# A change to a kernel

A Trainium2 kernel in raw Bass. Each change is traced through the code before it is run; then its result is given, and at the end why.

## The inputs

From the reference program:

~~~python
D_MODEL = 2048
BATCH = 1
SEQ = 256
DEPTH = 1
HEAD_DIM = 128
N_SB_HEADS = 8
N_NSA_HEADS = 8
N_NSA_KV = 2
NSA_GROUP = N_NSA_HEADS // N_NSA_KV
SB_WIDTH = N_SB_HEADS * HEAD_DIM
NSA_WIDTH = N_NSA_HEADS * HEAD_DIM
KV_WIDTH = N_NSA_KV * HEAD_DIM
MIX_WIDTH = SB_WIDTH + NSA_WIDTH
N_GATES = 3 * N_NSA_HEADS
IN_SPLITS = (SB_WIDTH, SB_WIDTH, SB_WIDTH, NSA_WIDTH, KV_WIDTH, KV_WIDTH, KV_WIDTH, KV_WIDTH, KV_WIDTH, KV_WIDTH, N_GATES)
IN_COLS = sum(IN_SPLITS)
Q_BLOCK = 128
CMP_BLOCK = 32
CMP_STRIDE = 16
CMP_HIDDEN = 256
SEL_BLOCK = 64
N_SELECT = 16
SEL_Q_CHUNK = 32
WINDOW = 512
N_BUCKETS = 32
MAX_DISTANCE = 128
PEER_HEADS = 8
PEER_N_KEYS = 128
PEER_N_EXPERTS = PEER_N_KEYS * PEER_N_KEYS
PEER_D_KEY = 256
PEER_TOPK = 16
PEER_TOKEN_CHUNK = 128
EPS = 1e-6
NEG = -1e30
BIG = 1e30
kernel_name = 'hybrid_sb_nsa_peer_layer'
_drawn_inputs = setup_inputs
def setup_inputs(seed: int = 0) -> dict:
    key = jax.random.key(seed)
    ks = jax.random.split(key, 19)
    f32 = jnp.float32
    L = DEPTH
    def nrm(k, shape, scale):
        return jax.random.normal(k, shape, f32) * scale
    def gain(k, shape):
        return 1.0 + 0.02 * jax.random.normal(k, shape, f32)
    return {
        'x': nrm(ks[0], (BATCH, SEQ, D_MODEL), 1.0),
        'norm1_g': gain(ks[1], (L, D_MODEL)),
        'w_in': nrm(ks[2], (L, D_MODEL, IN_COLS), D_MODEL ** -0.5),
        'cmp_pe': nrm(ks[3], (L, CMP_BLOCK, HEAD_DIM), 0.2),
        'cmp_k_w1': nrm(ks[4], (L, CMP_BLOCK * HEAD_DIM, CMP_HIDDEN), (CMP_BLOCK * HEAD_DIM) ** -0.5),
        'cmp_k_w2': nrm(ks[5], (L, CMP_HIDDEN, HEAD_DIM), CMP_HIDDEN ** -0.5),
        'cmp_v_w1': nrm(ks[6], (L, CMP_BLOCK * HEAD_DIM, CMP_HIDDEN), (CMP_BLOCK * HEAD_DIM) ** -0.5),
        'cmp_v_w2': nrm(ks[7], (L, CMP_HIDDEN, HEAD_DIM), CMP_HIDDEN ** -0.5),
        'q_norm_g': gain(ks[8], (L, HEAD_DIM)),
        'k_norm_g': gain(ks[9], (L, HEAD_DIM)),
        'rel_bias_table': nrm(ks[10], (N_BUCKETS, N_NSA_HEADS), 0.5),
        'sb_out_g': gain(ks[11], (L, SB_WIDTH)),
        'nsa_out_g': gain(ks[12], (L, NSA_WIDTH)),
        'w_out': nrm(ks[13], (L, MIX_WIDTH, D_MODEL), MIX_WIDTH ** -0.5),
        'norm2_g': gain(ks[14], (L, D_MODEL)),
        'peer_w_query': nrm(ks[15], (L, D_MODEL, PEER_HEADS * PEER_D_KEY), D_MODEL ** -0.5),
        'peer_sub_keys': nrm(ks[16], (L, PEER_HEADS, 2, PEER_N_KEYS, PEER_D_KEY // 2), (PEER_D_KEY // 2) ** -0.5),
        'peer_expert_u': nrm(ks[17], (L, PEER_N_EXPERTS, D_MODEL), D_MODEL ** -0.5),
        'peer_expert_v': nrm(ks[18], (L, PEER_N_EXPERTS, D_MODEL), 0.5),
    }
def setup_inputs(seed=0):
    import zlib
    import numpy as np
    out = dict(_drawn_inputs(seed))
    spreads = {}
    factors = {'q_norm_g': 3.388,
     'k_norm_g': 3.317,
     'sb_out_g': 28.928,
     'nsa_out_g': 29.453,
     'norm2_g': 16.037}
    for name, (base, spread) in spreads.items():
        noise = np.random.default_rng([zlib.crc32(name.encode()), seed]).standard_normal(out[name].shape)
        drawn = base * np.exp(spread * noise) if base else spread * noise
        out[name] = jnp.asarray(drawn.astype(out[name].dtype))
    for name, factor in factors.items():
        out[name] = (out[name] * factor).astype(out[name].dtype)
    return out
~~~

## The kernel

This version passes the check below. Parts that the changes do not touch are left out, as marked.

~~~python
from contextlib import ExitStack
import numpy as np
import concourse.bass as bass
from concourse import mybir
ALU = mybir.AluOpType
ACT = mybir.ActivationFunctionType
F32 = mybir.dt.float32
F32R = mybir.dt.float32r
U32 = mybir.dt.uint32
AX_X = mybir.AxisListType.X
P = 128
T = 256
# ... lines 13 to 16 left out
NH = 8
# ... lines 18 to 27 left out
TOPK = 16
# ... lines 29 to 37 left out
STEP = 1024
# ... lines 39 to 78 left out
HEADS = TT * NH
# ... lines 80 to 94 left out
PICKS = HEADS * TOPK
# ... lines 96 to 99 left out
        return [p for p in (2 * (k - 4), 2 * (k - 4) + 1) if 0 <= p < 10]
    return [k] if k < 10 else []
RING = 8
EARLY, EARLY_ROWS = 6, 12
OLD_HT = 4
U_WIDE = 84
NARROW = (2, 3, 0, 1, 6, 7)
WEIGHED = 2
V_ROW = 1280
# ... lines 109 to 122 stand in the diff
        return RING - EARLY + m % EARLY
    return (m - EARLY_ROWS) % RING if m < U_WIDE else NARROW[(m - U_WIDE) % len(NARROW)]
def before_in_place(m):
    return max((f for f in range(m) if u_place(f) == u_place(m)), default=-1)
def uses_of_place(m):
    return sum(u_place(f) == u_place(m) for f in range(m + 1))
def v_place(k):
    return k % V_FIRST_PLACES if k < V_BESIDE else (k - V_BESIDE) % V_PLACES
def v_before(k):
    return max((f for f in range(k) if v_place(f) == v_place(k)), default=-1)
def v_uses(k):
    return sum(v_place(f) == v_place(k) for f in range(k + 1))
def v_until(m):
    return max(0, m - V_FROM + 1) * 3 // 7
def v_at(m):
    return range(v_until(m - 1), v_until(m))
# ... lines 139 to 146 stand in the diff
    dist = np.maximum(T - np.arange(BIAS_W), 0)
    exact = N_BUCKETS // 2
    ratio = np.log(np.maximum(dist, 1).astype(np.float32) / np.float32(exact)) / np.float32(np.log(MAX_DISTANCE / exact))
    large = np.minimum(exact + (ratio * (N_BUCKETS - exact)).astype(np.int32), N_BUCKETS - 1)
    bucket = np.where(dist < exact, dist, large)
    return (np.arange(N_BUCKETS)[:, None] == bucket[None, :]).astype(np.float32)
def layer(nc, x, norm1_g, w_in, cmp_pe, cmp_k_w1, cmp_k_w2, cmp_v_w1, cmp_v_w2, q_norm_g, k_norm_g,
          rel_bias_table, sb_out_g, nsa_out_g, w_out, norm2_g, peer_w_query, peer_sub_keys,
          peer_expert_u, peer_expert_v, onehot, out):
    with ExitStack() as ctx:
        at_sbuf = {}
        def sb(name, shape, dt=F32):
            at_sbuf[name] = (nc.sbuf_base + 31) // 32 * 32
            return ctx.enter_context(nc.sbuf_tensor(name, shape, dt))
        sems = {}
        def sem(name):
            if name not in sems:
                sems[name] = ctx.enter_context(nc.semaphore(name))
            return sems[name]
# ... lines 166 to 174 left out
        ident = sb("ident", [P, P])
        iota = sb("iota", [P, P])
        gain_cols = sb("gain_cols", [P, G_ALL])
        pick_row = sb("pick_row", [P, PICKS], U32)
        pick_exp = sb("pick_exp", [P, PICKS])
        pick_dot = sb("pick_dot", [P, PICKS])
        pick_keys = sb("pick_keys", [P, 2, PICKS])
        picks_t = sb("picks_t", [P, 3, P])
        pick_act = sb("pick_act", [P, PICKS])
        pick_w = sb("pick_w", [P, PICKS])
        exp_sum = sb("exp_sum", [P, HEADS])
        diag = sb("diag", [P, DIAGS, P])
        small = sb("small", [P, 320])
        ps = ctx.enter_context(nc.psum_tensor("ps", [P, 8, 512], F32))
        psf = ps[:, :, :].rearrange("p b n -> p (b n)")
# ... lines 190 to 238 left out
        neg_tri, neg_ones, before = part(P), part(P), part(P)
# ... lines 240 to 261 left out
        ring = [part(D) for _ in range(2)]
        ring_rest = part(STEP)
# ... lines 264 to 274 left out
        head_ab = part(2 * TOPK).bitcast(U32).rearrange("p (s k) -> p s k", s=2)
        head_abf = part(2 * TOPK).rearrange("p (s k) -> p s k", s=2)
        A_X1T = BIG - KC * T - RAW * STEP
        assert at_big[0] <= A_X1T
        x1t = part(KC * T, A_X1T).rearrange("p (k n) -> p k n", k=KC)
        ahead = part(RAW * STEP).rearrange("p (s n) -> p s n", s=RAW)
        assert at_sbuf["raw"] == at_sbuf["big"] + 4 * BIG and at_sbuf["split_hi"] == at_sbuf["raw"] + 4 * RAW * STEP
        dense0 = nc.alloc_sbuf_tensor_at("dense0", [P, NKEYS, P], F32, offset=at_sbuf["big"] + 4 * A_X1T)
        dense1 = part(NKEYS * P, A_PROJ).rearrange("p (a t) -> p a t", a=NKEYS)
# ... lines 284 to 291 stand in the diff
        out_rows = out.rearrange("b (t p) d -> p (b t) d", p=P)
        win_k = w_in[0].rearrange("(k p) n -> p k n", p=P)
        wout_k = w_out[0].rearrange("(k p) n -> p k n", p=P)
        wq_k = peer_w_query[0].rearrange("(k p) n -> p k n", p=P)
        u_table, v_table = peer_expert_u[0], peer_expert_v[0]
        raw_loaded = [sem(f"raw_loaded{i}") for i in range(RAW)]
        cmp_loaded = {n: sem(f"cmp_loaded_{n}") for n in CMP_PLACES if n[:3] != "raw"}
        hi_done, split_done, split_free = sem("hi_done"), sem("split_done"), sem("split_free")
        acc_free = sem("acc_free")
# ... lines 301 to 303 left out
        v_gathered = [sem(f"v_gathered{i}") for i in range(V_PLACES)]
        dense_loaded = [sem(f"dense_loaded{i}") for i in range(DENSE_PLACES)]
        head_step, dotted, added, pe_added = sem("head_step"), sem("dotted"), sem("added"), sem("pe_added")
        token_made, group_moved, dense_used = sem("token_made"), sem("group_moved"), sem("dense_used")
# ... lines 308 to 317 left out
        def query_place(n):
# ... lines 319 to 321 left out
            if k == "rest":
                return ring_rest
# ... lines 324 to 326 left out
        def query_here(eng, n):
            eng.wait_ge(query_loaded[query_name(n)], 16 * sum(query_name(m) == query_name(n) for m in range(n + 1)))
# ... lines 329 to 331 left out
        def v_row(k):
            o = (v_place(k) + V_FIRST_PLACES) % V_PLACES
# ... lines 334 to 361 left out
        def _(sp):
            def load(slot, src, shape=None):
                dst = raw[:, slot, :]
                if shape:
                    dst = dst[:, 0:shape[0] * shape[1]].rearrange("p (a b) -> p a b", a=shape[0])
# ... lines 367 to 385 left out
            for src, row, n in ((norm2_g[0], G_NORM2, 16), (sb_out_g[0], G_MIX, 8),
                                (nsa_out_g[0], G_MIX + 8, 8), (q_norm_g[0], G_Q, 1), (k_norm_g[0], G_K, 1)):
                sp.dma_start(gain_rows[row:row + n, :], src.rearrange("(a n) -> a n", n=P)).then_inc(sem("gains_loaded"), 16)
# ... lines 389 to 395 left out
            for v, w2 in enumerate((cmp_k_w2, cmp_v_w2)):
# ... lines 397 to 407 left out
            def load_cmp(s):
                place, signal, _ = cmp_place(s)
# ... lines 410 to 432 left out
            for p, (c, n) in enumerate(OUT_ORDER):
# ... lines 434 to 440 left out
                if p == 9:
                    sp.wait_ge(sem("nsa_out"), 1)
                    sp.dma_start(SK, peer_sub_keys[0].rearrange("h s n d -> n (h s) d")).then_inc(sem("keys_loaded"), 16)
                    sp.dma_start(gain_row2, norm2_g.broadcast_to([P, D])).then_inc(sem("gain_row_loaded"), 16)
            for n in range(QUERY_CYCLED, QUERY_STEPS):
# ... lines 446 to 448 left out
                elif m in (RAW, RAW + 2):
                    sp.wait_ge(split_free, SP_END + SPLIT - (m == RAW))
                elif m >= QUERY_CYCLE:
                    sp.wait_ge(query_used, used_count(n - QUERY_CYCLE))
                elif m >= 2 * RAW:
# ... lines 454 to 456 left out
            sp.wait_ge(dotted, PICKS)
            for a in range(NKEYS):
                if a == DENSE_EARLY:
                    sp.wait_ge(token_made, TT * P)
                if a >= DENSE_PLACES:
                    sp.wait_ge(dense_used, a - DENSE_PLACES + 1)
                sp.dma_start(dense_rows[:, a % DENSE_PLACES, :], dense_src[:, a, V_ROW:D]).then_inc(dense_loaded[a % DENSE_PLACES], 16)
# ... lines 464 to 467 left out
            for t, w in enumerate((V_DENSE, V_DENSE - CHUNK)):
# ... lines 469 to 472 left out
        def _(pool):
            made = sem("constants")
            pool.memset(ident[:], 0.0).then_inc(made, 1)
# ... lines 476 to 479 left out
            pool.iota(iota[:], pattern=[[1, P]], base=0, channel_multiplier=0, allow_small_or_imprecise_dtypes=True).then_inc(made, 1)
            pool.memset(minus_half, -0.5).then_inc(made, 1)
            pool.wait_ge(made, 7)
            pool.affine_select(out=ident[:], in_=ident[:], compare_op=ALU.not_equal, fill=1.0, base=0,
# ... lines 484 to 490 left out
            def power(n, v):
                pool.wait_ge(sem("mean_square"), n)
                pool.tensor_tensor(v, v, minus_half[0:v.shape[0], 0:v.shape[1]], ALU.pow).then_inc(sem("inverse_rms"), 1)
            power(1, x_rstd)
            pool.wait_ge(sem("bias_rows"), 1)
            pool.dma_start(bias_dram[:, :, 0:BIAS_W], ROWB.unsqueeze(1).broadcast_to([NH, SHIFTS, BIAS_W])).then_inc(sem("bias_stored"), 16)
# ... lines 497 to 503 left out
            pool.wait_ge(sem("sb_products"), SB_PRODUCTS + SB_TURNED)
            for v in range(2):
                pool.memset(PROJ[:, v, 0:CMP_BLOCK * 64], 0.0).then_inc(sem("blocks_cleared"), 1)
            power(3, nrstd[:, TT * NH:24])
            power(4, rstd[:, 0:TT])
            power(5, krstd[0:NC])
            power(6, rstd[:, TT:2 * TT])
            power(7, rstd[:, 0:1])
            def v_gather(k):
# ... lines 513 to 522 stand in the diff
            for m in range(PICKS):
                if m in (0, 8):
                    pool.wait_ge(sem("first_rows"), m // 8 + 1)
                elif m % TOPK == 0:
                    pool.wait_ge(head_step, (m // TOPK + 1) * HEAD_OPS)
                if m == 0:
                    pool.wait_ge(split_free, SP_END + SPLIT)
                if m == EARLY - 1:
                    pool.wait_ge(sem("rows_gained"), TT * W_CHUNKS)
# ... lines 532 to 534 left out
                if f >= 0:
                    pool.wait_ge(dotted, f + 1)
                elif u_place(m) < RING - EARLY:
# ... lines 538 to 542 left out
            for k in range(V_BESIDE, PICKS):
                v_gather(k)
        @block.scalar
        def _(act):
# ... lines 547 to 554 left out
            def hi_steps(uses0, n0, a, b):
                for s in range(a, b):
                    loaded_at(s % RAW, uses0 + (s // RAW + 1))
                    act.wait_ge(split_free, n0 + s + 1)
                    act.activation(split_hi[:, s % SPLIT, :], raw[:, s % RAW, :], ACT.Copy).then_inc(hi_done, 1)
            def turned_hi(use, gain0, k0=0, k1=KC):
                for k in range(k0, k1):
# ... lines 562 to 564 left out
                    act.activation(ht[:, k, 0:T], psf[:, o:o + T], ACT.Copy,
                                   scale=gain_cols[:, gain0 + k:gain0 + k + 1]).then_inc(sem("ht_hi"), 1)
            def squares(src, dst):
                act.activation(XN[:, 1, 0:src.shape[1]], src, ACT.Square, accum_out=dst).then_inc(sem("act_squares"), 1)
            def scale_rows(n, src, a=0, b=D, r=1):
                act.wait_ge(sem("inverse_rms"), n)
                act.activation(XN[:, 1, a:b], src[:, 1, a:b], ACT.Copy, scale=rstd[:, r:r + 1]).then_inc(sem("rows_normed"), 1)
# ... lines 572 to 574 left out
            link(act.activation(gain_cols[:, 0:KC], psf[:, 0:KC], ACT.Copy))
# ... lines 576 to 578 left out
            act.activation(split_hi[:, 0, 0:CHUNK], raw[:, 0, 0:CHUNK], ACT.Copy).then_inc(sem("first_hi"), 1)
            act.activation(split_hi[:, 0, CHUNK:STEP], raw[:, 0, CHUNK:STEP], ACT.Copy).then_inc(hi_done, 1)
# ... lines 581 to 593 left out
            act.activation(gain_cols[:, KC:G_ALL], ps[:, 6, KC:G_ALL], ACT.Copy).then_inc(sem("gains_ready"), 1)
# ... lines 595 to 597 left out
            for n in range(BESIDE_STEPS):
                g = FIRST_BESIDE * STEPS_PER_CHUNK + n
                if n >= SPLIT:
                    loaded(act, g % RAW, RAW_IN + g)
                    act.wait_ge(split_free, SP_IN + g + 1)
                    act.activation(split_hi[:, g % SPLIT, :], raw[:, g % RAW, :], ACT.Copy).then_inc(hi_done, 1)
                b = n // 12
                if n % 12 == 1:
                    act.wait_ge(sem("sb_products"), SB_PRODUCTS * b + SB_TURNED)
                    act.activation(QKT[:, :, 0:T], ps[:, 4:8, 0:T], ACT.Copy, scale=SCALE).then_inc(sem("sb_acts"), 1)
# ... lines 608 to 610 left out
                if n % 12 == 4:
                    act.wait_ge(sem("sb_acts"), SB_ACTS * b + SB_ABS)
                    act.activation(T1f, T1f, ACT.Exp, scale=-1.0).then_inc(sem("sb_acts"), 1)
                if n % 12 == 5:
                    act.wait_ge(sem("sb_acts"), SB_ACTS * b + SB_EXP_ABS)
                    act.activation(T1f, T1f, ACT.Ln, bias=1.0).then_inc(sem("sb_acts"), 1)
# ... lines 617 to 620 left out
            for s in range(TAIL_STEPS):
                act.wait_ge(split_free, SP_TAIL + s + 1)
                act.activation(split_hi[:, s, 0:TAIL_K * N_GATES], tail_raw[:, s * TAIL_K * N_GATES:(s + 1) * TAIL_K * N_GATES], ACT.Copy).then_inc(hi_done, 1)
            act.wait_ge(split_free, SP_OUT + 2)
            act.activation(GATES_T, ps[0:N_GATES, 2, 0:T], ACT.Copy).then_inc(sem("gates_ready"), 1)
            def q_out(b):
                act.wait_ge(sem("q_turned"), b + 1)
                act.activation(QT.rearrange("p h n -> p (h n)")[:, b * 1024:(b + 1) * 1024], psf[:, 0:2 * 512], ACT.Copy,
                               scale=gain_cols[:, G_Q:G_Q + 1]).then_inc(sem("q_ready"), 1)
# ... lines 630 to 632 left out
            for t in range(TT):
                v = slice(t * N_GATES, (t + 1) * N_GATES)
                act.activation(gates[:, v], ps[:, 2, T + t * N_GATES:T + (t + 1) * N_GATES], ACT.Exp,
                               scale=x_minus[:, t:t + 1]).then_inc(sem("gate_exp"), 1)
# ... lines 637 to 643 left out
            def round_exp(r):
                act.wait_ge(sem("ns_shifted"), r + 1)
                for t in range(TT):
                    v = T1r[:, r % 4, t * P:(1 + 2 * t) * P]
                    act.activation(v, v, ACT.Exp, bias=round_low[:, r % 4, t:t + 1], scale=-1.0,
                                   accum_out=round_sum[:, r, t:t + 1]).then_inc(sem("ns_exp"), 1)
            def round_turned(r):
# ... lines 651 to 653 left out
                act.activation(T2r[:, r % 4, :], ps[:, 2 + r % 2, 0:3 * P], ACT.Copy).then_inc(sem("ns_pt"), 1)
            def slc_out(r):
                act.wait_ge(sem("ns_pv"), r + 1)
                act.wait_ge(sem("ns_coef"), r // 2 + 1)
                for t in range(TT):
                    act.activation(MIX[:, t, 1024 + r * HD:1024 + (r + 1) * HD], ps[:, 4, t * P:(t + 1) * P],
                                   ACT.Copy, scale=round_coef[:, r, t:t + 1]).then_inc(sem("slc_out"), 1)
# ... lines 661 to 667 left out
            act.activation(HGT.rearrange("p f n -> p (f n)"), ps[:, 7, CMP_HIDDEN:2 * CMP_HIDDEN], ACT.Copy).then_inc(sem("cmp_acts"), 1)
            round_exp(0)
            for i in range(ROUNDS + 1):
# ... lines 671 to 676 left out
                if i == 4:
                    act.wait_ge(sem("cmp_vectors"), CMP_SHIFTED)
                    act.activation(cmp_p, cmp_p, ACT.Exp, scale=-1.0).then_inc(sem("cmp_acts"), 1)
                if i in (6, 8, 10, 12):
                    j = (i - 6) // 2
                    act.wait_ge(sem("cmp_products"), CMP_P_TURNED + 2 * j)
                    act.activation(PCT[0:NC, 4 * j:4 * j + 4, :].rearrange("p b n -> p (b n)"), ps[0:NC, 7, :], ACT.Copy).then_inc(sem("cmp_acts"), 1)
# ... lines 684 to 693 left out
            def x1_columns(c):
                act.wait_ge(sem("x1_turned1"), c + 1)
                for k in range(4 * c, 4 * c + 4):
                    o = 5 * 512 + k % 4 * P
                    ins = act.activation(x1t[:, k, P:T], psf[:, o:o + P], ACT.Copy, scale=gain_cols[:, G_NORM2 + k:G_NORM2 + k + 1])
                ins.then_inc(sem("x1t_ready1"), 1)
            for p in range(8, len(OUT_ORDER)):
                if p >= 12:
                    hi_out(p)
                if p in (14, 16):
                    half = (p - 14) // 2
                    act.wait_ge(sem("keys_turned"), half + 1)
                    b = 4 if half else 2
                    act.activation(SKT[:, half * NH:(half + 1) * NH, :].rearrange("p w n -> p (w n)"), psf[:, b * 512:(b + 2) * 512],
                                   ACT.Copy).then_inc(sem("keys_ready"), 1)
            def query_out(c):
                act.wait_ge(query_used, (c + 1) * STEPS_PER_CHUNK)
                act.activation(PQT[:, 4 * c:4 * c + 4, :].rearrange("p w n -> p (w n)"), psf[:, 4 * 512:6 * 512], ACT.Copy).then_inc(sem("pq_ready"), 1)
            def head_exp(n):
                v = pick_exp[:, n * TOPK:(n + 1) * TOPK]
                act.wait_ge(head_step, (n + 1) * HEAD_OPS)
                t = place_of(n)[0]
                act.activation(v, v, ACT.Exp, scale=rstd[:, t:t + 1], accum_out=exp_sum[:, n:n + 1]).then_inc(sem("head_exp"), 1)
            def head_gelu(n):
                act.wait_ge(dotted, (n + 1) * TOPK)
                t = place_of(n)[0]
# ... lines 720 to 730 stand in the diff
                for c in range(2 * h, 2 * h + 2):
                    x1_columns(c)
            act.wait_ge(query_used, used_count(STEPS_PER_CHUNK - 1))
            act.activation(PQT[:, 0:4, P:T], ps[:, 1, :].rearrange("p (w n) -> p w n", w=4), ACT.Copy).then_inc(sem("pq_first"), 1)
            act.wait_ge(sem("inverse_rms"), 7)
            head_exp(0)
# ... lines 737 to 749 stand in the diff
                               ps[:, 3 + i % 2, :].rearrange("p (j a) -> p a j", j=GROUP_TOKENS), ACT.Copy).then_inc(group_moved, 1)
            for m in range(PICKS):
                n, k = divmod(m, TOPK)
                if m in QUERY_OUT:
                    query_out(QUERY_OUT[m])
                if k == 12 and n + 1 < HEADS:
                    if n + 1 == NH:
                        act.wait_ge(sem("inverse_rms"), 8)
                    head_exp(n + 1)
                if k == 1 and n:
                    head_gelu(n - 1)
                if m == TURN_0 + 1:
                    act.wait_ge(sem("picks_turned"), 1)
                    picks_here(0, 1, 1.0 / NKEYS)
                    picks_here(1, 2)
                    act.wait_ge(sem("picks_here"), 2)
                i = group_at(m)
                if i is not None:
# ... lines 768 to 774 stand in the diff
                    picks_here(0, 1, 1.0 / NKEYS)
                    picks_here(1, 1)
                for p in v_at(m):
                    pick_diag(p)
# ... lines 779 to 797 stand in the diff
            act.wait_ge(sem("dense_copied"), 1)
            act.dma_start(out_rows[:, 1, D - CHUNK:D], X[:, 1, D - CHUNK:D]).then_inc(out_stored, 16)
        @block.vector
        def _(dve):
            dve_step = sem("dve_step")
            steps = [0]
            def link(ins):
                steps[0] += 1
# ... lines 806 to 818 left out
            def squares(src, dst, dump=None):
                if dump is None:
                    dump = XN[:, 0, 0:src.shape[1]]
# ... lines 822 to 824 left out
            def turned_lo(use, gain0, k0=0, k1=KC):
                for k in range(k0, k1):
# ... lines 827 to 829 left out
                    dve.scalar_tensor_tensor(out=ht[:, k, T:2 * T], in0=psf[:, o:o + T],
# ... lines 831 to 865 left out
            def k_squares():
                for b, col in enumerate((COL_KSLC, COL_KWIN)):
# ... lines 868 to 876 left out
            def q_norm(t):
                v = q_rows[:, t, :].rearrange("p (h d) -> p h d", d=HD)
                dve.tensor_tensor(v, v, nrstd[:, t * NH:(t + 1) * NH].unsqueeze(2).broadcast_to([P, NH, HD]), ALU.mult).then_inc(sem("q_normed"), 1)
            def k_norm():
                dve.wait_ge(sem("inverse_rms"), norms[0])
                for b, col in enumerate((COL_KSLC, COL_KWIN)):
                    for t in range(TT):
                        v = PROJ[:, t, col:col + NG * HD].rearrange("p (g d) -> p g d", d=HD)
                        o = 16 + b * 4 + t * NG
                        ins = dve.tensor_tensor(v, v, nrstd[:, o:o + NG].unsqueeze(2).broadcast_to([P, NG, HD]), ALU.mult)
                ins.then_inc(sem("nsa_normed"), 1)
            def blocks():
                pe = gain_cols[:, G_PE:G_ALL].unsqueeze(2).broadcast_to([P, CMP_BLOCK, NC])
# ... lines 890 to 898 left out
            mask4 = before[:, :].unsqueeze(1).broadcast_to([P, 4, P])
# ... lines 900 to 972 left out
            dve.tensor_copy(KVC.rearrange("p b g n -> p (b g n)"), psf[:, 6 * 512:8 * 512]).then_inc(sem("kvc_ready"), 1)
# ... lines 974 to 998 left out
            dve.tensor_scalar(KT.rearrange("p b g n -> p (b g n)"), psf[:, 2 * 512:4 * 512], gain_cols[:, G_K:G_K + 1], -SCALE, ALU.mult, ALU.mult).then_inc(sem("k_ready"), 1)
# ... lines 1000 to 1027 left out
            def cmp_step(i):
# ... lines 1029 to 1035 left out
                if i == 1:
                    dve.wait_ge(sem("inverse_rms"), norms[0])
                    dve.tensor_tensor(KCV[0:NC, 0], KCV[0:NC, 0], krstd[0:NC].unsqueeze(2).broadcast_to([NC, NG, HD]), ALU.mult).then_inc(sem("cmp_vectors"), 1)
# ... lines 1039 to 1041 left out
                if i == 3:
# ... lines 1043 to 1050 left out
                    dve.tensor_tensor(cpr, cpr, row_max.unsqueeze(2).broadcast_to([P, 16, NC]), ALU.subtract).then_inc(sem("cmp_vectors"), 1)
                if i == 5:
# ... lines 1053 to 1059 left out
                    dve.tensor_tensor(cpr, cpr, coef.unsqueeze(2).broadcast_to([P, 16, NC]), ALU.mult).then_inc(sem("cmp_vectors"), 1)
# ... lines 1061 to 1106 left out
            def x1_columns(c):
                dve.wait_ge(sem("x1_turned0"), c + 1)
                gain = gain_cols[:, G_NORM2 + 4 * c:G_NORM2 + 4 * c + 4].unsqueeze(2).broadcast_to([P, 4, P])
# ... lines 1110 to 1136 left out
            def head_part(head, part):
# ... lines 1138 to 1146 left out
                elif part == 1:
# ... lines 1148 to 1152 left out
                elif part == 2:
# ... lines 1154 to 1156 left out
                elif part == 3:
# ... lines 1158 to 1160 left out
                elif part == 4:
# ... lines 1162 to 1164 left out
                    done(dve.tensor_tensor(head_sums.rearrange("p (a b) -> p a b", a=TOPK),
                                           head_top[:, 0, :].unsqueeze(2).broadcast_to([P, TOPK, TOPK]),
                                           head_top[:, 1, :].unsqueeze(1).broadcast_to([P, TOPK, TOPK]), ALU.add))
                elif part == 5:
# ... lines 1169 to 1173 left out
                elif part == 6:
# ... lines 1175 to 1178 left out
                elif part == 7:
# ... lines 1180 to 1182 left out
                    done(dve.tensor_tensor(pick_exp[:, head * TOPK:(head + 1) * TOPK], head_best,
                                           head_best[:, 0:1].broadcast_to([P, TOPK]), ALU.subtract))
                    after(20)
                    done(dve.tensor_copy(head_abf, head_ab))
                elif part == 8:
                    after(22)
                    done(dve.tensor_tensor(head_eq[:, :, :, :], head_abf.unsqueeze(3).broadcast_to([P, 2, TOPK, TOPK]),
                                           iota[:, 0:TOPK].unsqueeze(1).unsqueeze(1).broadcast_to([P, 2, TOPK, TOPK]), ALU.is_equal))
                    after(23)
                    done(dve.tensor_tensor(head_eq[:, :, :, :], head_eq[:, :, :, :], head_topf.unsqueeze(2).broadcast_to([P, 2, TOPK, TOPK]), ALU.mult))
# ... lines 1193 to 1204 left out
            def first_rows(half, keys):
                v = slice(8 * half, 8 * half + 8)
# ... lines 1207 to 1213 left out
                step(dve.tensor_tensor(eq, head_abf[:, :, v].unsqueeze(3).broadcast_to([P, 2, 8, keys]),
                                       iota[:, 0:keys].unsqueeze(1).unsqueeze(1).broadcast_to([P, 2, 8, keys]), ALU.is_equal))
                after()
                step(dve.tensor_tensor(eq, eq, head_topf[:, :, 0:keys].unsqueeze(2).broadcast_to([P, 2, 8, keys]), ALU.mult))
# ... lines 1218 to 1230 left out
            def sums_of(out, n):
                step(dve.tensor_tensor(out.rearrange("p (a b) -> p a b", a=n), head_top[:, 0, 0:n].unsqueeze(2).broadcast_to([P, n, n]),
                                       head_top[:, 1, 0:n].unsqueeze(1).broadcast_to([P, n, n]), ALU.add))
# ... lines 1234 to 1238 left out
            def pick_dot_of(m):
                row = row_here(dve, m)
                dve.tensor_tensor_reduce(row, row, XN[:, place_of(m // TOPK)[0], :], 1.0, 0.0, ALU.mult, ALU.add,
                                         pick_dot[:, m:m + 1]).then_inc(dotted, 1)
            def head_weights(n):
                v = slice(n * TOPK, (n + 1) * TOPK)
                dve.wait_ge(sem("head_acted"), n + 1)
                dve.wait_ge(sem("exp_inverse"), n + 1)
                dve.scalar_tensor_tensor(out=pick_w[:, v], in0=pick_exp[:, v], scalar=exp_sum[:, n:n + 1], in1=pick_act[:, v],
                                         op0=ALU.mult, op1=ALU.mult).then_inc(sem("head_weighted"), 1)
            def weigh(n):
# ... lines 1250 to 1281 stand in the diff
            lo8, hi8 = slice(0, 8), slice(8, 16)
            dve.wait_ge(sem("scores"), 1)
            first_keys(lo8, lambda s: score_at(0, s))
            sums_of(first_sums, 8)
            best_of(lo8, first_sums)
            first_rows(0, 8)
            for s in range(2):
                step(dve.match_replace(head_s[:, s, :], head_top[:, s, lo8], score_at(0, s), -3.0e38))
            assert first_step[0] == FIRST_READ
# ... lines 1291 to 1300 left out
            dve.tensor_tensor(pick_exp[:, 0:TOPK], head_best, head_best[:, 0:1].broadcast_to([P, TOPK]), ALU.subtract).then_inc(sem("first_exp"), 1)
# ... lines 1302 to 1308 left out
            for m in range(PICKS):
                n, k = divmod(m, TOPK)
                pick_dot_of(m)
                if n + 1 < HEADS:
                    for part in parts_at(n, k):
                        head_part(n + 1, part)
                if n and k == WEIGHED:
                    weigh(n - 1)
                i = group_at(m)
                if i is not None:
# ... lines 1319 to 1341 stand in the diff
                v = X[:, t, V_ROW:V_ROW + w]
                dve.tensor_tensor(v, v, psf[:, DENSE_BANK + c:DENSE_BANK + c + w], ALU.add).then_inc(sem("dense_out"), 1)
        @block.tensor
        def _(pe):
            def turn_rows(use, normed, k0=0, k1=KC):
                pe.wait_ge(sem("rows_normed"), normed)
                for k in range(k0, k1):
                    for t in range(TT):
                        o = turned_at(use, k) + t * P
                        ins = pe.transpose(psf[:, o:o + P], XN[:, t, k * P:(k + 1) * P], ident[:, :])
                    if k % 2:
                        ins.then_inc(sem("rows_turned"), 1)
            def gemm_step(acc, slot, ks, width, n, halves=False):
                if not halves:
                    pe.wait_ge(split_done, n + 1)
                for j, k in enumerate(ks):
# ... lines 1358 to 1377 left out
            def turn_head(bank, o, col):
                for t in range(TT):
                    ins = pe.transpose(ps[:, bank, o + t * P:o + (t + 1) * P], PROJ[:, t, col:col + HD], ident[:, :])
                return ins
            def sb_turn(b):
                for h in range(4):
                    for s, col in enumerate((COL_QSB, COL_KSB)):
# ... lines 1385 to 1430 left out
            def keep_busy(n):
                for _ in range(n):
# ... lines 1433 to 1438 left out
            pe.transpose(psf[:, 0:KC], gain_rows[G_NORM1:G_NORM1 + KC, :], ident[0:KC, 0:KC]).then_inc(sem("gain1_turned"), 1)
            def turn_x(q):
                pe.wait_ge(sem(f"x_loaded{q}"), 16)
                for k in range(4 * q, 4 * q + 4):
                    for t in range(TT):
                        o = turned_at(0, k) + t * P
                        ins = pe.transpose(psf[:, o:o + P], X[:, t, k * P:(k + 1) * P], ident[:, :])
# ... lines 1446 to 1452 left out
            for s in range(STEPS_PER_CHUNK):
# ... lines 1454 to 1461 left out
                if s == 4:
                    pe.wait_ge(sem("gains_loaded"), 16 * 6)
                    pe.transpose(ps[:, 6, 0:G_ALL], gain_rows[0:G_ALL, :], ident[0:G_ALL, 0:G_ALL]).then_inc(sem("gains_turned"), 1)
# ... lines 1465 to 1471 left out
            for n in range(BESIDE_STEPS):
# ... lines 1473 to 1489 left out
                if n == BESIDE_STEPS - 1:
                    for v, col in enumerate((COL_KCMP, COL_VCMP)):
# ... lines 1492 to 1511 left out
            def cmp_stage(i):
                if i == 2:
                    pe.wait_ge(sem("cmp_vectors"), CMP_KC)
                    for g in range(NG):
                        ins = pe.transpose(ps[:, 7, 16 * g:16 * g + NC], KCV[0:NC, 0, g, :], ident[0:NC, 0:NC])
# ... lines 1517 to 1526 left out
                if i in (6, 8, 10, 12):
# ... lines 1528 to 1532 left out
                    for b in range(4):
                        o = (4 * j + b) * NC
                        ins = pe.transpose(ps[0:NC, 7, b * P:(b + 1) * P], cmp_p[:, o:o + NC], ident[:, :])
# ... lines 1536 to 1548 left out
            def round_turn(r):
# ... lines 1550 to 1552 left out
                for j in range(3):
                    ins = pe.transpose(ps[:, 2 + r % 2, j * P:(j + 1) * P], T1r[:, r % 4, j * P:(j + 1) * P], ident[:, :])
# ... lines 1555 to 1575 left out
            for t in range(TT):
                ins = pe.transpose(ps[:, 2, T + t * N_GATES:T + (t + 1) * N_GATES], GATES_T[:, t * P:(t + 1) * P], ident[0:N_GATES, 0:N_GATES])
# ... lines 1578 to 1581 left out
            for b, col in enumerate((COL_KSLC, COL_KWIN)):
# ... lines 1583 to 1596 left out
            for f in range(2):
                ins = pe.transpose(ps[:, 7, CMP_HIDDEN + f * P:CMP_HIDDEN + (f + 1) * P], HG[:, f * P:(f + 1) * P], ident[:, :])
# ... lines 1599 to 1623 left out
            def turn_keys(half):
                b = 4 if half else 2
                for w in range(NH):
                    ins = pe.transpose(psf[:, b * 512 + w * P:b * 512 + (w + 1) * P], SK[:, half * NH + w, :], ident[:, :])
                ins.then_inc(sem("keys_turned"), 1)
            def turn_x1(c, t):
# ... lines 1630 to 1635 left out
                for k in range(4 * c, 4 * c + 4):
                    o = (4 + t) * 512 + k % 4 * P
                    ins = pe.transpose(psf[:, o:o + P], X[:, t, k * P:(k + 1) * P], ident[:, :])
# ... lines 1639 to 1704 left out
                    pe.wait_ge(head_step, (head - 4) * HEAD_OPS + 6)
                if h < 2:
                    pe.wait_ge(sem("pq_first"), 3 if t else h + 1)
                else:
                    pe.wait_ge(sem("pq_ready"), h // 2)
                for s in range(2):
                    ins = pe.matmul(score_at(head, s), PQT[:, 2 * h + s, t * P:(t + 1) * P], SKT[:, 2 * h + s, :], start=True, stop=True)
                ins.then_inc(sem("scores"), 1)
            def pick_add(k):
# ... lines 1714 to 1723 stand in the diff
                    v = slice(t * TILE_PICKS, (t + 1) * TILE_PICKS)
                    src = pick_w[:, v] if o == 2 else pick_keys[:, o, v]
                    ins = pe.transpose(psf[:, DENSE_BANK + o * P:DENSE_BANK + (o + 1) * P], src, ident[:, :])
                ins.then_inc(sem("picks_turned"), 1)
# ... lines 1728 to 1744 stand in the diff
                for t in range(TT):
                    for c, w in ((0, CHUNK), (CHUNK, V_DENSE - CHUNK)) if t == 0 else ((0, V_DENSE - CHUNK), (V_DENSE - CHUNK, CHUNK)):
                        o = DENSE_BANK + t * V_DENSE + c
                        ins = pe.matmul(psf[:, o:o + w], dense_w[t][:, a, :], row[:, c:c + w],
                                        start=a == 0 and not (t and c == 0), stop=a == NKEYS - 1, skip_group_check=True)
                ins.then_inc(dense_used, 1)
            def add_x1():
                pe.matmul(ps[:, 7, :], ident[:, :], X[:, 1, D - CHUNK:D], start=False, stop=False, skip_group_check=True)
            out_tile(len(OUT_ORDER) - 1, 0).then_inc(sem("last_out"), 1)
# ... lines 1754 to 1773 left out
            for m in range(PICKS):
                n, k = divmod(m, TOPK)
                if m in QUERY_MADE:
                    if m > TOPK:
                        pe.wait_ge(dotted, m - 4)
                    queries(*QUERY_MADE[m])
                if k == TOPK - 1 and n + 2 < HEADS:
                    head_scores(n + 2)
                if m == TURN_0:
                    pe.wait_ge(sem("head_weighted"), NH)
                    turn_picks(0, (0, 1, 2))
                i = group_at(m - 1)
                if i is not None:
                    group(0, i)
                if m == TURN_1:
                    pe.wait_ge(head_step, HEADS * HEAD_OPS)
                    turn_picks(1, (0, 1))
                for p in v_at(m):
                    pick_add(p)
            pe.wait_ge(sem("head_weighted"), HEADS)
# ... lines 1794 to 1801 stand in the diff
                if a == 0:
                    add_x1()
_INS = ['x', 'norm1_g', 'w_in', 'cmp_pe', 'cmp_k_w1', 'cmp_k_w2', 'cmp_v_w1', 'cmp_v_w2', 'q_norm_g', 'k_norm_g',
        'rel_bias_table', 'sb_out_g', 'nsa_out_g', 'w_out', 'norm2_g', 'peer_w_query', 'peer_sub_keys',
        'peer_expert_u', 'peer_expert_v']
def kernel(**inputs):
    import numpy as _np
    import concourse.bacc as _bacc
# ... lines 1810 to 1813 left out
    for name in _INS:
        a = _np.ascontiguousarray(inputs[name])
        arrays[f"in_{name}"] = a
        args.append(nc.dram_tensor(f"in_{name}", a.shape, _mybir.dt.from_np(a.dtype), kind="ExternalInput").ap())
    a = bucket_onehot()
    arrays["bucket_onehot"] = a
    args.append(nc.dram_tensor("bucket_onehot", a.shape, _mybir.dt.from_np(a.dtype), kind="ExternalInput").ap())
# ... lines 1821 to 1824 left out
~~~

## The check

Each version is built for the chip and then run in the instruction-level simulator with its race detector on. The run must end, and the outputs must be finite and agree with the reference within bounds. A version can fail by a data race, a semaphore race, a deadlock, NaN or inf, wrong values, a read of memory that it has not written, or a refusal by the build. The simulator fills memory that was never written with NaN and refuses most reads of bytes that still belong to an earlier tile. The race detector takes semaphore waits and drains, with what follows from them, as order. Queue order serves between TensorE's matmuls and transposes, except in the row-tile case below; on another engine it does not order a compute instruction's write after an earlier compute instruction's read, whatever the distance. It also counts as data races, when nothing orders them, two engines on one PSUM bank and 32-partition quadrant, reads included; two matmuls from different row tiles of one tiling mode into one bank and quadrant; and two Pool instructions in which different Q7 cores both read or both write the same 16 partitions, the cores being counted from each operand's start partition. A wait on an engine's compute instruction covers its earlier compute instructions. Most reads of SBUF or PSUM bytes last written under another tensor's name are refused, padding included.

## Change 1, to the kernel above

~~~diff
--- before.py
+++ after.py
@@ -109,14 +109,17 @@
 V_DENSE = D - V_ROW
 V_FROM, V_BESIDE = 88, 72
 V_FIRST_PLACES, V_PLACES = 3, 6
-V_ON_PE = 80
 DIAGS = 4
 TILE_PICKS = NH * TOPK
 GROUP_TOKENS = 4
 GROUPS = P // GROUP_TOKENS
 HOT = 4
 TURN_0, GROUP_0, GROUP_EVERY, TURN_1 = 133, 140, 3, 246
-DENSE_PLACES, DENSE_EARLY = 5, 3
+DENSE_PLACES, DENSE_EARLY = 5, 1
+SEAM_HOT = 3
+SEAM = sorted([(i, "dve", i) for i in range(GROUPS) if i % 3] + [(i + 2, "pe", i) for i in range(GROUPS) if i % 2])
+SEAM_V = {(e, i): V_BESIDE + n for n, (_, e, i) in enumerate(SEAM)}
+V_AFTER = V_BESIDE + len(SEAM)
 DENSE_BANK = 5 * 512
 def u_place(m):
     if m < EARLY_ROWS:
@@ -139,8 +142,12 @@
 def group_at(m):
     i, rest = divmod(m - GROUP_0, GROUP_EVERY)
     return i if rest == 0 and 0 <= i < GROUPS else None
-def dve_hot_b(j):
-    return j % 4 != 3
+def v_on_pe(k):
+    return k < V_BESIDE or (k < V_AFTER and SEAM[k - V_BESIDE][1] == "pe")
+def pe_adds(k):
+    return sum(v_on_pe(f) for f in range(k))
+def dve_adds(k):
+    return k - pe_adds(k)
 def used_count(n):
     return USED_ORDER.index(n) + 1 if n < QUERY_CYCLED else n + 1
 def bucket_onehot():
@@ -284,8 +291,9 @@
         dense_w = (dense0, dense1)
         dense_rows = part(DENSE_PLACES * V_DENSE).rearrange("p (s n) -> p s n", s=DENSE_PLACES)
         assert A_XN <= at_big[0] - DENSE_PLACES * V_DENSE and at_big[0] <= A_X1T
-        hot1 = dense_rows[:, DENSE_EARLY:, :].rearrange("p s n -> p (s n)")[:, 0:HOT * 2 * P].rearrange("p (j s n) -> p j s n", j=HOT, s=2)
-        hots = (ring_rest.rearrange("p (j s n) -> p j s n", j=HOT, s=2), hot1)
+        hot0 = ring_rest.rearrange("p (j s n) -> p j s n", j=HOT, s=2)
+        hot1 = dense_rows[:, DENSE_EARLY:, :].rearrange("p s n -> p (s n)")[:, 0:SEAM_HOT * 2 * GROUP_TOKENS * P].rearrange(
+            "p (i s j n) -> p i s j n", i=SEAM_HOT, s=2, j=GROUP_TOKENS)
         v_rows = nc.alloc_sbuf_tensor_at("v_rows", [P, OLD_HT * D], F32, offset=at_sbuf["ht"])
         head_eq = sb("head_eq", [P, 2, TOPK, TOPK])
         x_rows = x.rearrange("b (t p) d -> p (b t) d", p=P)
@@ -513,10 +521,10 @@
                 f = v_before(k)
                 if f < 0:
                     pool.wait_ge(dotted, U_WIDE if v_place(k) < V_FIRST_PLACES else PICKS - len(NARROW) + 4)
-                elif f < V_ON_PE:
-                    pool.wait_ge(pe_added, f + 1)
+                elif v_on_pe(f):
+                    pool.wait_ge(pe_added, pe_adds(f) + 1)
                 else:
-                    pool.wait_ge(added, f + 1 - V_ON_PE)
+                    pool.wait_ge(added, dve_adds(f) + 1)
                 pool.indirect_dma_start(v_row(k), None, v_table,
                                         bass.IndirectOffsetOnAxis(pick_row[:, k:k + 1], 0)).then_inc(v_gathered[v_place(k)], 16)
             assert [u_place(m) for m in range(PICKS - 2, PICKS)] == [0, 1]
@@ -720,11 +728,12 @@
                 act.activation(pick_act[:, n * TOPK:(n + 1) * TOPK], pick_dot[:, n * TOPK:(n + 1) * TOPK],
                                ACT.Gelu_apprx_tanh, scale=rstd[:, t:t + 1]).then_inc(sem("head_acted"), 1)
             def pick_diag(m):
-                if m % TOPK == 0:
+                if m % TOPK == 0 or m >= V_BESIDE:
                     act.wait_ge(sem("head_weighted"), m // TOPK + 1)
-                if m >= DIAGS:
-                    act.wait_ge(pe_added, m - DIAGS + 1)
-                act.activation(diag[:, m % DIAGS, :], ident[:, :], ACT.Copy, scale=pick_w[:, m:m + 1]).then_inc(sem("diag_made"), 1)
+                j = pe_adds(m)
+                if j >= DIAGS:
+                    act.wait_ge(pe_added, j - DIAGS + 1)
+                act.activation(diag[:, j % DIAGS, :], ident[:, :], ACT.Copy, scale=pick_w[:, m:m + 1]).then_inc(sem("diag_made"), 1)
             for h in range(2):
                 act.wait_ge(sem("first_queries"), h + 1)
                 act.activation(PQT[:, 2 * h:2 * h + 2, 0:P], ps[:, 2 * h, 0:2 * P].rearrange("p (w n) -> p w n", w=2), ACT.Copy).then_inc(sem("pq_first"), 1)
@@ -737,13 +746,17 @@
             def picks_here(o, n, scale=1.0):
                 act.activation(picks_t[:, o:o + n, :].rearrange("p s n -> p (s n)"), psf[:, DENSE_BANK + o * P:DENSE_BANK + (o + n) * P],
                                ACT.Copy, scale=scale).then_inc(sem("picks_here"), 1)
-            def hot_b(t, j):
-                v = hots[t][:, j % HOT, 1, :]
+            def hot_b(j):
+                v = hot0[:, j % HOT, 1, :]
                 act.activation(v, iota[:, :], ACT.Square, bias=picks_t[:, 1, j:j + 1], scale=-1.0).then_inc(sem("hot_squared"), 1)
-                squared[0] += 1
-                act.wait_ge(sem("hot_squared"), squared[0])
-                act.activation(v, v, ACT.Relu, bias=1.0, scale=-1.0).then_inc(sem("hot_b"), 1)
-            squared = [0]
+                act.wait_ge(sem("hot_squared"), j + 1)
+                act.activation(v, v, ACT.Relu, bias=1.0, scale=-1.0).then_inc(sem("hot_act"), 1)
+            def hot_weights(i):
+                act.wait_ge(sem("hot_pair"), 2 * i + 1)
+                for j in range(GROUP_TOKENS):
+                    v = hot1[:, i % SEAM_HOT, 0, j, :]
+                    token = i * GROUP_TOKENS + j
+                    act.activation(v, v, ACT.Copy, scale=picks_t[:, 2, token:token + 1]).then_inc(sem("hot_act"), 1)
             def group_out(t, i):
                 act.wait_ge(token_made, t * P + (i + 1) * GROUP_TOKENS)
                 act.activation(dense_w[t][:, :, i * GROUP_TOKENS:(i + 1) * GROUP_TOKENS],
@@ -768,7 +781,7 @@
                     if i:
                         group_out(0, i - 1)
                     for j in range(i * GROUP_TOKENS, (i + 1) * GROUP_TOKENS):
-                        hot_b(0, j)
+                        hot_b(j)
                 if m == TURN_1 + 1:
                     group_out(0, GROUPS - 1)
                     act.wait_ge(sem("picks_turned"), 2)
@@ -779,19 +792,16 @@
             head_gelu(HEADS - 1)
             act.wait_ge(sem("picks_turned"), 3)
             picks_here(2, 1)
+            act.wait_ge(sem("picks_here"), 5)
             for i in range(GROUPS):
-                for j in range(i * GROUP_TOKENS, (i + 1) * GROUP_TOKENS):
-                    if not dve_hot_b(j):
-                        if j >= HOT:
-                            act.wait_ge(token_made, P + j - HOT + 1)
-                        hot_b(1, j)
+                hot_weights(i)
                 if i:
                     group_out(1, i - 1)
-                if i % 2 == 0 and V_BESIDE + i // 2 < V_ON_PE:
-                    pick_diag(V_BESIDE + i // 2)
+                if ("pe", i) in SEAM_V:
+                    pick_diag(SEAM_V["pe", i])
             group_out(1, GROUPS - 1)
             act.wait_ge(sem("out_ready"), 1)
-            act.wait_ge(added, TILE_PICKS - V_ON_PE)
+            act.wait_ge(added, dve_adds(TILE_PICKS))
             act.dma_start(out_rows[:, 0, 0:V_ROW], X[:, 0, 0:V_ROW]).then_inc(out_stored, 16)
             act.wait_ge(dense_used, NKEYS)
             act.activation(X[:, 1, D - CHUNK:D], ps[:, 7, :], ACT.Copy).then_inc(sem("dense_copied"), 1)
@@ -1250,32 +1260,35 @@
                 dve.wait_ge(sem("head_exp"), n + 1)
                 dve.reciprocal(exp_sum[:, n:n + 1], exp_sum[:, n:n + 1]).then_inc(sem("exp_inverse"), 1)
                 head_weights(n)
-            def hot_free(t, j):
-                if t * P + j >= HOT:
-                    dve.wait_ge(token_made, t * P + j - HOT + 1)
-            def hot_a(t, j):
-                dve.tensor_scalar(hots[t][:, j % HOT, 0, :], iota[:, :], picks_t[:, 0, j:j + 1], picks_t[:, 2, j:j + 1],
+            def hot_a(j):
+                if j >= HOT:
+                    dve.wait_ge(token_made, j - HOT + 1)
+                dve.tensor_scalar(hot0[:, j % HOT, 0, :], iota[:, :], picks_t[:, 0, j:j + 1], picks_t[:, 2, j:j + 1],
                                   ALU.is_equal, ALU.mult).then_inc(sem("hot_a"), 1)
-            def hot_b(t, j):
-                dve.tensor_scalar(hots[t][:, j % HOT, 1, :], iota[:, :], picks_t[:, 1, j:j + 1], None, ALU.is_equal).then_inc(sem("hot_b_dve"), 1)
+            def hot_pair(i):
+                if i >= SEAM_HOT:
+                    dve.wait_ge(token_made, P + (i - SEAM_HOT + 1) * GROUP_TOKENS)
+                shape = [P, GROUP_TOKENS, P]
+                for s in range(2):
+                    picks = picks_t[:, s, i * GROUP_TOKENS:(i + 1) * GROUP_TOKENS]
+                    dve.tensor_tensor(hot1[:, i % SEAM_HOT, s, :, :], iota[:, :].unsqueeze(1).broadcast_to(shape),
+                                      picks.unsqueeze(2).broadcast_to(shape), ALU.is_equal).then_inc(sem("hot_pair"), 1)
             def v_add(k):
                 t = place_of(k // TOPK)[0]
                 row = v_here(dve, k)
+                if dve_adds(k):
+                    dve.wait_ge(added, dve_adds(k))
                 if k == PICKS - 1:
-                    dve.wait_ge(added, k - V_ON_PE)
                     for h in range(2):
                         v = slice(h * V_ROW // 2, (h + 1) * V_ROW // 2)
                         dve.scalar_tensor_tensor(out=X[:, t, v], in0=row[:, v], scalar=pick_w[:, k:k + 1], in1=X[:, t, v],
                                                  op0=ALU.mult, op1=ALU.add).then_inc(sem("half_added"), 1)
                     return
-                if k > V_ON_PE:
-                    dve.wait_ge(added, k - V_ON_PE)
                 v = X[:, t, 0:V_ROW]
                 dve.scalar_tensor_tensor(out=v, in0=row, scalar=pick_w[:, k:k + 1], in1=v, op0=ALU.mult, op1=ALU.add).then_inc(added, 1)
             def tile_out(n):
-                dve.wait_ge(pe_added, V_ON_PE)
-                if n:
-                    dve.wait_ge(added, n)
+                dve.wait_ge(pe_added, pe_adds(PICKS))
+                dve.wait_ge(added, n)
                 v = X[:, 0, 0:V_ROW]
                 dve.tensor_tensor(v, v, psf[:, 0:V_ROW], ALU.add).then_inc(sem("out_ready"), 1)
                 dve.wait_ge(sem("out_ready"), 1)
@@ -1319,23 +1332,19 @@
                     if i == 0:
                         dve.wait_ge(sem("picks_here"), 2)
                     for j in range(i * GROUP_TOKENS, (i + 1) * GROUP_TOKENS):
-                        hot_free(0, j)
-                        hot_a(0, j)
+                        hot_a(j)
+            dve.wait_ge(dotted, PICKS)
+            dve.wait_ge(sem("picks_here"), 4)
+            hot_pair(0)
             weigh(HEADS - 1)
-            dve.wait_ge(dotted, PICKS)
-            dve.wait_ge(sem("picks_here"), 5)
-            n = V_ON_PE
-            for i in range(GROUPS):
-                for j in range(i * GROUP_TOKENS, (i + 1) * GROUP_TOKENS):
-                    hot_free(1, j)
-                    hot_a(1, j)
-                    if dve_hot_b(j):
-                        hot_b(1, j)
-                if i >= GROUPS // 2 and i % 2:
-                    v_add(n)
-                    n += 1
-            tile_out(n - V_ON_PE)
-            for k in range(n, PICKS):
+            dve.wait_ge(sem("head_weighted"), HEADS)
+            for i in range(1, GROUPS):
+                hot_pair(i)
+                if ("dve", i) in SEAM_V:
+                    v_add(SEAM_V["dve", i])
+            for k in range(V_AFTER, PICKS):
+                if k == V_AFTER + V_PLACES:
+                    tile_out(dve_adds(k))
                 v_add(k)
             dve.wait_ge(dense_used, NKEYS)
             for t, c, w in ((0, 0, V_DENSE), (1, V_DENSE, V_DENSE - CHUNK)):
@@ -1714,10 +1723,11 @@
                 row = v_here(pe, k)
                 if k == 0:
                     pe.wait_ge(sem("pq_first"), 3)
-                pe.wait_ge(sem("diag_made"), k + 1)
+                j = pe_adds(k)
+                pe.wait_ge(sem("diag_made"), j + 1)
                 for c in range(0, V_ROW, CHUNK):
                     w = min(CHUNK, V_ROW - c)
-                    ins = pe.matmul(psf[:, c:c + w], diag[:, k % DIAGS, :], row[:, c:c + w], start=k == 0, stop=k == V_ON_PE - 1)
+                    ins = pe.matmul(psf[:, c:c + w], diag[:, j % DIAGS, :], row[:, c:c + w], start=k == 0, stop=j == pe_adds(PICKS) - 1)
                 ins.then_inc(pe_added, 1)
             def turn_picks(t, parts):
                 for o in parts:
@@ -1728,17 +1738,17 @@
             def group(t, i):
                 if t * GROUPS + i >= 2:
                     pe.wait_ge(group_moved, t * GROUPS + i - 1)
+                if t:
+                    pe.wait_ge(sem("hot_pair"), 2 * (i + 1))
                 for j in range(i * GROUP_TOKENS, (i + 1) * GROUP_TOKENS):
-                    pe.wait_ge(sem("hot_a"), t * P + j + 1)
-                    if t == 0:
-                        pe.wait_ge(sem("hot_b"), j + 1)
-                    elif dve_hot_b(j):
-                        pe.wait_ge(sem("hot_b_dve"), sum(dve_hot_b(f) for f in range(j + 1)))
+                    pe.wait_ge(sem("hot_act"), t * P + j + 1)
+                    if t:
+                        key, half = hot1[:, i % SEAM_HOT, 0, j % GROUP_TOKENS, :], hot1[:, i % SEAM_HOT, 1, j % GROUP_TOKENS, :]
                     else:
-                        pe.wait_ge(sem("hot_b"), P + sum(not dve_hot_b(f) for f in range(j + 1)))
+                        pe.wait_ge(sem("hot_a"), j + 1)
+                        key, half = hot0[:, j % HOT, 0, :], hot0[:, j % HOT, 1, :]
                     o = j % GROUP_TOKENS * P
-                    pe.matmul(ps[:, 3 + i % 2, o:o + P], hots[t][:, j % HOT, 1, :], hots[t][:, j % HOT, 0, :],
-                              start=True, stop=True).then_inc(token_made, 1)
+                    pe.matmul(ps[:, 3 + i % 2, o:o + P], half, key, start=True, stop=True).then_inc(token_made, 1)
             def dense(a):
                 pe.wait_ge(dense_loaded[a % DENSE_PLACES], 16 * (a // DENSE_PLACES + 1))
                 row = dense_rows[:, a % DENSE_PLACES, :]
@@ -1794,8 +1804,8 @@
             turn_picks(1, (2,))
             for i in range(GROUPS):
                 group(1, i)
-                if i % 2 and V_BESIDE + i // 2 < V_ON_PE:
-                    pick_add(V_BESIDE + i // 2)
+                if ("pe", i) in SEAM_V:
+                    pick_add(SEAM_V["pe", i])
             pe.wait_ge(group_moved, TT * GROUPS)
             for a in range(NKEYS):
                 dense(a)
~~~

### Trace

1. Hunks in order.
 - Constants: `V_ON_PE` goes, `DENSE_EARLY` 3→1, and `SEAM_HOT`, `SEAM`, `SEAM_V`, `V_AFTER` are new.
 - Helpers `v_on_pe`, `pe_adds`, `dve_adds` replace `dve_hot_b`.
 - `hot0` on `ring_rest`; `hot1` becomes three slots over dense_rows places 1 to 4.
 - Pool gather waits on `pe_added`/`added` by owner.
 - ACT `pick_diag` counts by `pe_adds`; `hot_b` serves tile 0 only; `hot_weights` is new; `hot_act` replaces `hot_b`.
 - ACT picks_here and seam loops, and the out-store wait.
 - DVE `hot_a`, `hot_pair`, `v_add`, `tile_out` and the seam loop.
 - PE `pick_add`, `group` and the seam loop; banks 0 to 4.

2. The lists. DVE entries are i in 0..31 with i%3≠0: 21. PE entries are odd i: 16, with sort key i+2. `V_AFTER` = 72+37 = 109. The order begins 72 dve1, 73 dve2, 74 pe1, 75 dve4, 76 dve5, 77 pe3, 78 dve7, 79 pe5. It ends 103 dve28, 104 dve29, 105 pe27, 106 dve31, 107 pe29, 108 pe31. Within each engine k rises with i, so `pe_adds` and `dve_adds` match issue order. `pe_adds(PICKS)` = 72+16 = 88. `v_until(255)` = 168*3//7 = 72, so the main loop still covers picks 0 to 71. All of 72 to 108 lie in the first 128 picks.

3. Does `hot1` fit, and is its shape right? dense_rows is 5 places of 768 words. `dense_rows[:, 1:, :]` is 4*768 = 3072, and the slice is 3*2*4*128 = 3072. The rearrange leaves n = 128. It fits exactly and misses place 0.

4. Can dense loads land on live `hot1` bytes? SP loads a=0 into place 0 after `dotted` 256, then at a == 1 waits `token_made` 256 before place 1. That count is the last PE matmul of tile 1, which itself follows every write of `hot1` through `hot_pair` and `hot_act`. Closed by `if a == DENSE_EARLY`.

5. Who used these bytes before? The region may overlap XN, read by `pick_dot_of`. DVE now waits `dotted` 256 ahead of `hot_pair(0)`; that wait covers all earlier DVE work. The old code let SP overwrite places 1 and 2 at the same `dotted` count. For places 3 and 4 the extra condition drops from `picks_here` 5 to 4; count 4 follows PE's TURN_1 transposes, which wait `head_step` for all heads, so score and head scratch work is finished as well. Every `hot1` byte read is written first by `hot_pair`.

6. Are the `picks_t` counts right? ACT increments `picks_here` 2 times for tile 0, then two more at m=247 for slots 0 and 1, giving 4, then `picks_here(2, 1)` gives 5. `hot_pair` reads slots 0 and 1 only, so 4 suffices. `hot_weights` reads slot 2 after ACT's own wait for 5. The tile 1 write of slot 2 follows `picks_turned` 3, which follows `head_weighted` 16 on DVE, later than every `hot_a` read of slot 2. Slot 0's rewrite follows `group_out(0, 31)`, which needs `token_made` 128, itself behind `hot_a` 128. No race.

7. `hot_pair(0)`: s=0 writes slot 0 keys, count 1; s=1 writes halves, count 2. ACT waits 1 and scales keys in place, four `hot_act` increments above tile 0's 128, giving 129 to 132. PE waits `hot_pair` 2 and `hot_act` 128+j+1. For i=3 DVE waits `token_made` 128+4, group 0; for i=16 it waits 128+56, groups through 13; for i=31 it waits 128+116, groups through 28. Each is the former tenant i-3. ACT's in-place access is covered through PE's `hot_act` wait.

8. Values and legality. `picks` is [P, 4] broadcast along keys and iota is broadcast along tokens: partition is the pick, middle the token, last the key. Equality then times `picks_t[:, 2, token]` equals the old fused is_equal and mult. Matmul operands keep the order: half stationary, weighted key moving. The inputs start at partition 0, so the different-quadrant hang in the Trainium skill's VectorE page does not arise. ACT takes scale as a [P, 1] pointer, also allowed by its ScalarE page.

9. Tile 0: `hot_b(j)` waits `hot_squared` j+1; it is the only incrementer, so the count is exact. Reuse of hot0 halves: `group_out(0, i-1)` waits `token_made` 4i before group i's `hot_b`. `hot_a` keeps its j-3 wait. Closed.

10. Diagonals. For k=74, j=72: ACT waits `pe_added` 69, fills slot 0, count 73; PE waits 73. For k=108, j=87: wait 84, slot 3, stop set. Start is only at k=0 in banks 0 to 2; group matmuls clear only banks 3 and 4, so partial sums survive.

11. Gather waits. k=72, 73, 74 reuse the places of 69, 70, 71 and wait `pe_added` 70, 71, 72. k=75 to 77 keep the `dotted` waits. k=78 waits `added` 1 for 72; k=80 waits `pe_added` 73 for 74; k=114 waits `pe_added` 88 for 108; k=115 waits `added` for 109, 21+1 = 22. All match.

12. Is there a cycle at the seam? DVE at i waits groups up to i-3 and a gather whose requirement lies six picks back. For dve31 (106) that is 100 = pe23; for pe31 (108) it is 102 = pe25, plus 101 = dve26, whose `hot_pair(26)` needs group 23. ACT at i does `hot_weights(i)`, then `group_out(1, i-1)`, then the diagonal; PE's group i needs `group_out(1, i-2)` from ACT's previous trip. First trip: DVE does `hot_pair(0)` before `weigh(15)`; that needs `picks_here` 4, reached inside ACT's pick loop; `weigh` needs `head_gelu(15)`, which ACT issues before waiting `picks_turned` 3. PE's third turn waits `head_weighted` 16. No edge returns.

13. `v_add` and `tile_out`. v_add(72) has count 0; v_add(73) waits 1; v_add(106) waits 20. At k=115 `tile_out(27)` waits `pe_added` 88 and `added` 21+6 = 27, adds banks 0 to 2, then waits `out_ready`; v_add(115) therefore sees the sum. PE is writing only banks 5 to 7 by then. ACT's store waits `added` 128-88 = 40, the increment of k=127, and `out_ready` 1. k=255 waits 167 = 255-88. Weights are safe behind `head_weighted` 16.

14. Bank 5: the slot 2 transposes follow `head_weighted` 16, behind ACT's later `head_gelu`, so earlier ACT reads of the bank are over; dense starts after `group_moved` 64. The SP store lines are left out; nothing printed shows them naming removed constants.

15. No fault found. The riskiest new access is the reuse of a `hot1` slot written by two engines, closed by `dve.wait_ge(token_made, P + (i - SEAM_HOT + 1) * GROUP_TOKENS)`; the seam order closes the deadlock question. The forecast is a pass.

Verdict before the run: it passes the check (chance of passing: 88 in 100).

### Result

The version passed the check. It also gave the right result on a Trainium2 chip.

## Why change 1 passed

A near version failed with a data race:

~~~text
RaceCondition: Single-core race (core 0)
READ(picks_t) without proper synchronization with prior op WRITE(picks_t) which is Activation instruction #671, but this READ is only synchronized with Activation instructions through #670.
Prior Instruction I-3883 : ACT Activation wait:S[picks_turned]>=3 out=[dt.float32@picks_t_set+256:[[384, 128], [1, 128]]] in=[dt.float32@ps_set+2816:[[4096, 128], [1, 128]], 0, 1, 0] func=ActivationFunctionType.Copy  update:S[picks_here]++1
[cut]
~~~

From that version to this one:

~~~diff
--- before.py
+++ after.py
@@ -793,4 +793,5 @@
             act.wait_ge(sem("picks_turned"), 3)
             picks_here(2, 1)
+            act.wait_ge(sem("picks_here"), 5)
             for i in range(GROUPS):
                 hot_weights(i)
~~~

The easiest place to break was the move of the weight multiply from DVE to ACT. Before the change DVE's `hot_a` read `picks_t` slot 2 as a scalar for tile 1 too, behind its own `dve.wait_ge(sem("picks_here"), 5)`. Now, for tile 1, DVE waits only for 4 and reads slots 0 and 1, while `hot_weights` reads slot 2 as `scale=picks_t[:, 2, token:token + 1]`, on the engine that wrote it in `picks_here(2, 1)`. Issue order on ACT does not make that read safe: the check counts waits and drains as order, and the Trainium skill's VectorE page reports, for an unwaited ScalarE accumulator output used as the next op's `scale`, a stale read.

The line that orders it is `act.wait_ge(sem("picks_here"), 5)`: two increments for tile 0, two after `TURN_1`, and the fifth from this write. The near version lacks only that line. Its message names ACT #671, which waits `picks_turned` 3 and writes `picks_t_set+256`, which is slot 2, and a read synchronized only through #670. The reader is likely the first `hot_weights` activation; the message is cut. The wait on `hot_pair` does not help, since DVE's `hot_pair(0)` waits for `picks_here` 4, not 5.

The trace in hindsight. The forecast was right. Step 6 decided it: "hot_weights reads slot 2 after ACT's own wait for 5" names the very line whose removal gave the race, and its count of five recounts. The final step ranked the `hot1` slot reuse as riskiest; its wait closes it, but the near version broke on `picks_t` instead. The run settles the seam order of step 12, the `pe_added` and `added` counts of steps 11 and 13, and the `hot1` bytes of steps 3 to 5 in the simulator; the chip run gave the right result as well. Step 14 said that the SP store lines are left out and leaned on that only for removed names; the build settles it.

To carry over. When a change moves the read of a per-partition scalar onto the engine that writes it, check that a wait or an explicit drain, or what follows from them, orders the read after that write, for example the engine's wait on its own write's semaphore at the count which includes that write, since queue order on ScalarE does not cover it.
